# A change to a kernel

A Trainium2 kernel in Tile. Each change is traced through the code before it is run; then its result is given, and at the end why.

## The inputs

From the reference program:

~~~python
D_MODEL = 1024
BATCH = 1
SEQ = 512
DEPTH = 1
N_META = 16
SSM_WIDTH = D_MODEL // 2
SSM_GROUP = 16
SSM_GROUPS = SSM_WIDTH // SSM_GROUP
SSM_STATE = 64
MLSTM_WIDTH = D_MODEL // 2
MLSTM_HEADS = 4
MLSTM_HEAD_DIM = MLSTM_WIDTH // MLSTM_HEADS
MLSTM_CHUNK = 64
QK_CONV = 4
FFN_DIM = 2816
FFN_CONV = 3
NORM_EPS = 1e-6
PAD_LOG_INPUT_GATE = -1e4
IN_WIDTHS = (SSM_WIDTH, MLSTM_WIDTH, MLSTM_WIDTH, MLSTM_WIDTH, MLSTM_WIDTH, MLSTM_HEADS, MLSTM_HEADS, D_MODEL, D_MODEL)
IN_SPLITS = tuple(int(s) for s in np.cumsum(IN_WIDTHS)[:-1])
N_IN = int(sum(IN_WIDTHS))
HEAD_DIM = 64
N_HEADS = D_MODEL // HEAD_DIM
N_MOBA = N_HEADS // 4
N_FOX = (N_HEADS - N_MOBA) // 2
N_DIL = N_HEADS - N_MOBA - N_FOX
N_ALIBI = N_MOBA + N_DIL
MOBA_BLOCK = 256
MOBA_TOPK = 3
MOBA_QCHUNK = 32
FOX_QBLOCK = 128
DIL_PAIRS = ((128, 1), (512, 4), (2048, 16))
DIL_BLOCK = 128
D_FF = 4 * D_MODEL
QKV_COLS = 3 * D_MODEL
FOX_GATE_COLS = N_FOX * HEAD_DIM
W_MOBA = N_MOBA * HEAD_DIM
EPS = 1e-6
def setup_inputs(seed=0):
    out = dict(first_inputs(seed))
    for name, value in second_inputs(seed + 1).items():
        if name != "x":
            out[name + "_2"] = value
    return out
def setup_inputs(seed=0):
    import zlib
    import numpy as np
    out = dict(_drawn_inputs(seed))
    spreads = {}
    factors = {'g_mix_post': 3.292,
     'ssm_lambda_re': 8.0,
     'b_qk_conv': 4.444,
     'g_head_norm': 3.896,
     'g_ffn_pre': 3.214,
     'g_ffn_post': 4.757,
     'b_ffn_conv': 4.746,
     'attn_norm_2': 5.109,
     'b_forget_2': 3.489,
     'q_gain_2': 8.0,
     'k_gain_2': 8.0,
     'out_gain_2': 6.346,
     'mlp_norm_2': 4.356}
    for name, (base, spread) in spreads.items():
        noise = np.random.default_rng([zlib.crc32(name.encode()), seed]).standard_normal(out[name].shape)
        drawn = base * np.exp(spread * noise) if base else spread * noise
        out[name] = __import__('jax').numpy.asarray(drawn.astype(out[name].dtype))
    for name, factor in factors.items():
        out[name] = (out[name] * factor).astype(out[name].dtype)
    return out
~~~

## The kernel

This version passes the check below. Parts that the changes do not touch are left out, as marked.

~~~python
import math
from contextlib import ExitStack
import numpy as np
import concourse.bass as bass
import concourse.tile as tile
from concourse import mybir
from concourse._compat import with_exitstack
F = mybir.dt.float32
R = mybir.dt.float32r
I32 = mybir.dt.int32
AF = mybir.ActivationFunctionType
OP = mybir.AluOpType
PSUM = bass.MemoryType.PSUM
D = 1024
L = 528
S = 512
HF = 258
# ... lines 18 to 31 left out
def layout(i):
# ... lines 33 to 37 left out
    def cols(a):
# ... lines 39 to 82 left out
    o["wo1"] = tiles(i["w_out"][0])
# ... lines 84 to 100 left out
    mult = ((off <= 128).astype(int) + (off % 4 == 0) + (off % 16 == 0)) * (off >= 0)
# ... lines 102 to 108 left out
class Core:
    def __init__(self, tc, ctx, I, O, dbg=False):
        self.dbg = dbg
        self.wpx, self.wi = None, 0
        self.tc, self.nc, self.I, self.O, self.ctx = tc, tc.nc, I, O, ctx
        nc = tc.nc
        self.cp = ctx.enter_context(tc.tile_pool(name="const", bufs=1))
        self.wp = ctx.enter_context(tc.tile_pool(name="weights", bufs=2))
        self.xp = ctx.enter_context(tc.tile_pool(name="xn", bufs=1))
        self.sp = ctx.enter_context(tc.tile_pool(name="small", bufs=2))
        self.sp.tile([128, 8], F, name="pad", bufs=1)
        self.ones = self.cp.tile([128, 1], F, name="ones")
        nc.vector.memset(self.ones, 1.0)
        self.vec = self.cp.tile([128, NVEC], F, name="vec")
        nc.scalar.dma_start(self.vec, I["vec"])
        warm = self.cp.tile([128, 1], F, name="warm")
        nc.scalar.activation(warm, self.ones, AF.Square)
        self.idn = self.cp.tile([128, 128], F, name="idn")
        nc.gpsimd.memset(self.idn, 1.0)
        nc.gpsimd.affine_select(self.idn, self.idn, pattern=[[1, 128]], compare_op=OP.is_equal, fill=0.0,
                                base=0, channel_multiplier=-1)
        self.xh = self.xp.tile([128, 8, L], R, name="xh")
        self.xl = self.xp.tile([128, 8, L], R, name="xl")
        self.x2h, self.x2l = (x.rearrange("p k n -> p (k n)")[:, : 8 * S].rearrange("p (k n) -> p k n", n=S)
                              for x in (self.xh, self.xl))
    def v(self, name, c=0, n=1, p=128):
        b = VEC[name][0]
        return self.vec[:p, b + c : b + c + n]
    def split_w(self, src, n, eng=None, parts=None):
        nc = self.nc
        self.wi += 1
        wp = self.wpx if self.wpx is not None and self.wi % 2 else self.wp
        raw = self.wp.tile([128, 1024], F, name="wr", tag="wr", bufs=3)
        dst = raw[:, :n]
        nc.sync.dma_start(dst if len(src.shape) == 2 else dst.rearrange("p (m k) -> p m k", m=src.shape[1]), src)
        hi, lo = parts or (wp.tile([128, 1024], R, name=nm, tag=nm, bufs=2) for nm in ("wh", "wl"))
        nc.scalar.copy(hi[:, :n], raw[:, :n])
        (eng or nc.vector).tensor_sub(lo[:, :n], raw[:, :n], hi[:, :n].bitcast(F))
        return hi.rearrange("p (k m) -> p k m", m=128), lo.rearrange("p (k m) -> p k m", m=128)
    def mm3(self, outs, w, kt, xh, xl, first=True, last=True, order=None):
        hi, lo = w
        order = order or range(kt)
        for k in order:
            for t, (a, x) in enumerate(((hi, xh), (hi, xl), (lo, xh))):
                for p, o in enumerate(outs):
                    self.mm = self.nc.tensor.matmul(o, a[:, k, :], x(k, p), start=first and k == order[0] and t == 0,
                                                    stop=last and k == order[-1] and t == 2)
# ... lines 156 to 171 left out
    def tok_rstd(self, ps, acc, starts, scale=1.0 / D, spin=None):
        nc, n = self.nc, len(starts)
        for i, a in enumerate(acc):
            last = self.tok_sum(ps, a, starts, i == 0, i == len(acc) - 1)
            if spin is not None and spin[i]:
                self.spin(*spin[i], last)
        return self.tok_finish(ps, n, scale)
    def tok_sum(self, ps, a, starts, first, last):
        for j, s in enumerate(starts):
            ins = self.nc.tensor.matmul(ps[:, j : j + 1], a[:, s : s + 128], self.ones, start=first and j == 0,
                                        stop=last, skip_group_check=True)
        return ins
    def tok_finish(self, ps, n, scale=1.0 / D):
        nc = self.nc
        v = self.sp.tile([128, n], F, name="ms", tag=f"ms{n}")
        nc.vector.tensor_scalar(v, ps[:, :n], scale, EPS, op0=OP.mult, op1=OP.add)
        return self.rsqrt(v, n)
    def bcast_cols(self, cols, placed):
        for j, o in placed:
            ins = self.nc.tensor.transpose(o, cols[:, j : j + 1].to_broadcast([128, 128]), self.idn)
        return ins
    def spin(self, ps, n, after=None):
        with self.tc.issue_after(after.ins) if after is not None else ExitStack():
            for _ in range(n):
                self.nc.tensor.matmul(ps[:, :128], self.idn, self.idn, start=True, stop=True, skip_group_check=True)
    def exp_small(self, x, n):
# ... lines 198 to 203 left out
        nc.vector.tensor_scalar(k, xc, 1.4426950408889634, 12582912.0, op0=OP.mult, op1=OP.add)
        nc.vector.tensor_scalar_add(k, k, -12582912.0)
        r = t("ex_r")
        nc.vector.scalar_tensor_tensor(r, k, -0.693359375, xc, op0=OP.mult, op1=OP.add)
        nc.vector.scalar_tensor_tensor(r, k, 2.12194440e-4, r, op0=OP.mult, op1=OP.add)
        p = t("ex_p")
        nc.vector.tensor_scalar_mul(p, r, 1.0 / 5040)
        for c in (720, 120, 24, 6, 2, 1):
            nc.vector.scalar_tensor_tensor(p, p, 1.0 / c, r, op0=OP.add, op1=OP.mult)
        e = t("ex_e", I32)
        nc.vector.tensor_scalar(e, k, 127.0, 8388608.0, op0=OP.add, op1=OP.mult)
        o = t("ex_o")
        nc.vector.scalar_tensor_tensor(o, p, 1.0, e.bitcast(F), op0=OP.add, op1=OP.mult)
        return o
HEADTOK = (14, 270)
def mixer(c):
    nc, tc, I = c.nc, c.tc, c.I
    V, A, P = nc.vector, nc.scalar, nc.gpsimd
    xh, xl = c.xh, c.xl
    with ExitStack() as ctx:
# ... lines 224 to 226 left out
        for t, base in ((c.m4, 0), (c.mB, -112)):
            P.memset(t, 0.0)
            P.affine_select(t, t, pattern=[[1, 128]], compare_op=OP.is_ge, fill=NEG, base=base, channel_multiplier=-1)
        pd, pm = c.pd, c.pm
        def dense_ps():
            return pd.tile([128, 2, 512], F, name="d", tag="d")
        def misc():
            return pm.tile([128, 512], F, name="m", tag="m")
        hp = ctx.enter_context(tc.tile_pool(name="heads", bufs=1))
# ... lines 236 to 238 left out
        ssm = Ssm(c, hp, fs, misc, dr)
        with tc.tile_pool(name="xin", bufs=7, side="right") as xi:
            xts = []
            wgh = Mlstm.gate_weights(c, hp)
            for k in range(8):
                xt = xi.tile([128, L], F, name="xt")
                nc.sync.dma_start(xt, I["hT"][k])
                if k == 7:
                    w0 = c.split_w(I["w1"][0], 1024)
                xts.append(xt)
                A.activation(xh[:, k], xt, AF.Copy, scale=c.v("g_mix_pre", k))
                V.scalar_tensor_tensor(xl[:, k], xt, c.v("g_mix_pre", k), xh[:, k].bitcast(F),
                                       op0=OP.mult, op1=OP.subtract)
            parts = []
            for k in range(8):
                sq = xi.tile([128, L], F, name="sq", tag="sq" if k % 2 else f"acc{k}", bufs=2 if k % 2 else 1)
                A.activation(sq, xts[k], AF.Square)
                if k % 2:
                    V.tensor_add(parts[-1], parts[-1], sq)
                else:
                    parts.append(sq)
            cols = c.tok_rstd(misc(), parts, (0, 128, 256, 384, 400))
        rstd = mp.tile([128, L], F, name="rstd")
        rst2 = mp.tile([128, 2, HF], F, name="rst2")
        pa, pb = misc(), misc()
        c.bcast_cols(cols, [(0, pa[:, 0:128]), (1, pa[:, 128:256]), (2, pa[:, 256:384])])
        c.bcast_cols(cols, [(2, pb[:, 0:128]), (3, pb[:, 128:256]), (4, pb[:, 144:272])])
        A.copy(rstd[:, 0:256], pa[:, 0:256])
        A.copy(rstd[:, 256:528], pb[:, 0:272])
        A.copy(rst2[:, 0], pa[:, 14:272])
        A.copy(rst2[:, 1], pb[:, 14:272])
        rstd2v = rstd.rearrange("p (a b) -> p a b", a=2)
        def proj_full(idx, w=None):
            w = w or c.split_w(I["w1"][idx], 1024)
            ps = dense_ps()
            c.mm3([ps[:, 0, :264], ps[:, 1, :264]], w, 8,
                  lambda k, p: xh[:, k, 264 * p : 264 * p + 264], lambda k, p: xl[:, k, 264 * p : 264 * p + 264])
            return ps
        def proj_part(src, n=1024, a=None, b=None):
            w = c.split_w(src, n)
            ps = dense_ps()
            if a is None:
                fa = lambda k, p: xh[:, k, HEADTOK[p] : HEADTOK[p] + HF]
                fb = lambda k, p: xl[:, k, HEADTOK[p] : HEADTOK[p] + HF]
            else:
                fa, fb = (lambda k, p: a[:, k, p]), (lambda k, p: b[:, k, p])
            c.mm3([ps[:, 0, :HF], ps[:, 1, :HF]], w, n // 128, fa, fb)
            return ps
        fs2 = fctx.enter_context(tc.tile_pool(name="front2", bufs=1))
        ssm.fs2 = fs2
        ml = Mlstm(c, hp, misc, rstd, proj_full, proj_part, rst2)
# ... lines 290 to 292 left out
        coeffs, first, root = ssm.coeffs(), ml.proj(0), c.root
        for m in range(4):
            with tc.high_priority():
                w = c.split_w(I["w1"][m], 1024) if m else w0
# ... lines 297 to 306 left out
        for m in range(4):
            next(first, None)
# ... lines 309 to 315 left out
        first = ml.proj(1)
        ssm.kernel(0)
        ssm.kernel(1)
        ml.rows(fs2)
        for m in range(4):
            next(first, None)
# ... lines 322 to 330 left out
        for _ in first:
# ... lines 332 to 335 left out
        ybh = bp.tile([128, 4, 2, HF], R, name="ybh")
        ybl = bp.tile([128, 4, 2, HF], R, name="ybl")
        cctx = ctx.enter_context(ExitStack())
        ml.cp = cctx.enter_context(tc.tile_pool(name="core", bufs=1))
# ... lines 340 to 343 left out
        ya = hp.tile([128, 2, 4, 2, HF], R, name="ya", tag="A17")
        yah, yal = ya[:, 0], ya[:, 1]
        mgh = hp.tile([128, 8, 2, HF], R, name="mgh", tag="B18")
        mgl = [None] * 8
        def glu():
            yas = yield from ssm.back(yp)
            for m in range(4):
                for p in range(2):
                    t = yas[:, m, HEADTOK[p] : HEADTOK[p] + HF]
                    A.copy(yah[:, m, p], t)
                    V.tensor_sub(yal[:, m, p], t, yah[:, m, p].bitcast(F))
            yield
            for m in range(4):
                ps = proj_part(I["wglu"][m], 512, yah, yal)
                sg = yp.tile([128, 2, HF], F, name="sg", tag="sg", bufs=2)
                A.activation(sg, ps[:, :, :HF], AF.Sigmoid)
                for p, n in ((0, 256), (1, HF)):
                    t = yas[:, m, HEADTOK[p] : HEADTOK[p] + n]
                    V.tensor_mul(t, t, sg[:, p, :n])
                yield
            for m in range(4):
                for p in range(2):
                    t = yas[:, m, HEADTOK[p] : HEADTOK[p] + HF]
                    A.copy(yah[:, m, p], t)
                    V.tensor_sub(yal[:, m, p], t, yah[:, m, p].bitcast(F))
        def merge(m):
            sig = []
            for j in range(2):
                ps = proj_part(I["w1"][20 + 2 * m + j])
                own = m == 0 or m == 1 and j == 0
                sg = (gp if own else hp).tile([128, 2, HF], F, name=f"sg{j}", tag=f"sig{m}{j}" if own else "sig",
                                              bufs=1 if own else 7)
                V.tensor_mul(sg, ps[:, :, :HF], rst2)
                A.activation(sg, sg, AF.Sigmoid)
                sig.append(sg)
            yield
            for j, (a, b) in enumerate(((yah, yal), (ybh, ybl))):
                ps = proj_part(I["wab"][m, j], 512, a, b)
                V.tensor_mul(sig[j], ps[:, :, :HF], sig[j])
            P.tensor_add(sig[0], sig[0], sig[1])
            A.copy(mgh[:, m], sig[0])
            mgl[m] = hp.tile([128, 2, HF], R, name="mgl", tag="qkv", bufs=11)
            V.tensor_sub(mgl[m], sig[0], mgh[:, m].bitcast(F))
        side = glu()
        weave([ml.core(0, ybh, ybl), ml.proj(2)])
        weave([ml.core(1, ybh, ybl), ml.proj(3)])
        pipe = [merge(m) for m in range(8)]
        weave([ml.core(2, ybh, ybl)], side, pipe[:2], limit=3, skip=1)
        weave([ml.core(3, ybh, ybl)], side, pipe[2:4])
        for _ in side:
            pass
        for m in range(9):
            if 3 < m < 8:
                next(pipe[m])
            if m:
                for _ in pipe[m - 1]:
                    pass
        yctx.close()
        cctx.close()
        bctx.close()
        rp = c.ctx.enter_context(tc.tile_pool(name="resid", bufs=1, side="right"))
        c.x1 = y = rp.tile([128, 8, 2, HF], F, name="x1")
# ... lines 406 to 447 stand in the diff
    while live or once:
        for g in list(live):
            if next(g, live) is live:
                live.remove(g)
        skip -= 1
        if side is not None and limit > 0 and skip < 0:
            next(side, None)
            limit -= 1
# ... lines 456 to 469 stand in the diff
            sq = self.pool.tile([128, self.n], F, name="nsq", tag="nsq", bufs=2)
        c.nc.scalar.activation(sq if a == 1 else sq.rearrange("p (a b) -> p a b", a=a), y, AF.Square)
        if self.k == 0 or self.k >= self.count - self.direct:
            self.parts.append(sq)
        else:
# ... lines 475 to 482 stand in the diff
        starts = (0, 128, 256, 384) if n == 512 else (0, 128, 256, 384, 388)
        rs = outs() if callable(outs) else None
        first = outs[0] if rs is None else rs
        cols = c.tok_rstd(ps, self.parts, starts, scale, [(first, k) for k in spins[2 - len(self.parts) : 2]])
        if n == 512:
            last = c.bcast_cols(cols, [(j, first[:, 128 * j : 128 * j + 128]) for j in range(4)])
        else:
            c.bcast_cols(cols, [(0, first[:, 0:128]), (1, first[:, 128:256]), (2, first[:, 256:384])])
            last = c.bcast_cols(cols, [(j, outs[1][:, s - 256 : s - 128]) for j, s in ((2, 256), (3, 384), (4, 388))])
        if idle is not None:
# ... lines 493 to 500 stand in the diff
        if self.n == S:
            h, l = (t[:, k].rearrange("p (a b) -> p a b", a=2)[:, a] for t in (c.x2h, c.x2l))
        else:
            h, l = (t[:, k].rearrange("p (a b) -> p a b", a=2)[:, a, :HF] for t in (c.xh, c.xl))
        nc.scalar.activation(h, x[:, a], AF.Copy, scale=c.v(self.g, k))
        nc.vector.scalar_tensor_tensor(l, x[:, a], c.v(self.g, k), h.bitcast(F), op0=OP.mult, op1=OP.subtract)
    def split(self, k, x):
        self.part(k, x)
        self.add(x, 2)
    def finish(self, ps, starts):
        return self.c.tok_rstd(ps, self.parts, starts)
class Ssm:
    def __init__(self, c, pool, front, misc, dram):
        self.c, self.ss, self.misc, self.dr = c, front, misc, dram
        self.hp = pool
        ss = front
        self.rb = ss.tile([128, 2, G, GH], F, name="ssm_b", tag="t4", bufs=2)
        self.rc = ss.tile([128, 2, G, GH], F, name="ssm_c")
        self.CA = pool.tile([128, G, 9, GH], F, name="CA", tag="B18")
        self.X = pool.tile([128, 2, G, NCH], F, name="X", tag="A17")
        self.Yi = pool.tile([128, G, NCH], F, name="Yi")
        self.AR = pool.tile([128, 2, 2, G], F, name="AR")
        self.U, self.ws, self.tm = {}, {}, {}
    def pads(self):
        ss, dram = self.ss, self.dr
        z = ss.tile([GH, 8, 112], F, name="z", tag="t4", bufs=2)
        self.c.nc.vector.memset(z, 0.0)
        self.kd = []
        for i in range(4):
            kd = dram.tile([GH, 8, 240], F, name="kd", tag=f"kd{i}", bufs=1)
            self.c.nc.scalar.dma_start(kd[:, :, :112], z)
            self.kd.append(kd)
    def load(self):
        nc, I = self.c.nc, self.c.I
        nc.sync.dma_start(self.rb.rearrange("p a g h -> p a (g h)"), I["ssm"][:, 0:2])
        nc.sync.dma_start(self.rc.rearrange("p a g h -> p a (g h)"), I["ssm"][:, 2:4])
    def t32(self, nm, n=G, dt=F):
        return self.ss.tile([128, n], dt, name=nm, tag=f"sm{n}", bufs=13)
    def coeffs(self):
        c, nc, ss = self.c, self.c.nc, self.ss
        V, A = nc.vector, nc.scalar
# ... lines 542 to 550 left out
        V.tensor_scalar(k, th, 1.0 / (2 * math.pi), 12582912.0, op0=OP.mult, op1=OP.add)
# ... lines 552 to 555 left out
        V.scalar_tensor_tensor(r, k, -c1, th, op0=OP.mult, op1=OP.add)
        V.scalar_tensor_tensor(r, k, -c2, r, op0=OP.mult, op1=OP.add)
        V.scalar_tensor_tensor(r, k, -c3, r, op0=OP.mult, op1=OP.add)
# ... lines 559 to 571 left out
        for lo, n in ((1, 1), (2, 2), (4, 4)):
            br = pr[:, lo : lo + 1].to_broadcast([128, n, G]) if n > 1 else pr[:, lo : lo + 1]
            bi = pi[:, lo : lo + 1].to_broadcast([128, n, G]) if n > 1 else pi[:, lo : lo + 1]
            xr, xi = pr[:, 1 : 1 + n], pi[:, 1 : 1 + n]
            yr, yi = pr[:, lo + 1 : lo + 1 + n], pi[:, lo + 1 : lo + 1 + n]
            m1 = ss.tile([128, 4, G], F, name="m1", tag="cm", bufs=2)
            V.tensor_mul(yr, xr, br)
# ... lines 579 to 581 left out
            V.tensor_mul(yi, xr, bi)
# ... lines 583 to 622 left out
    def powers(self):
        V = self.c.nc.vector
        t = self.fs2.tile([128, 2, 9, G], F, name="cpow", tag="ws", bufs=2)
# ... lines 626 to 628 left out
    def table(self, eng, out, tmp, x1, x2, p1, p2, gs, e0, ne):
# ... lines 630 to 633 left out
        def pb(p):
            return p[:, e0 : e0 + ne, gs : gs + n].rearrange("p e g -> p g e").unsqueeze(3).to_broadcast(shp)
        eng.tensor_tensor(tmp, xb(x2), pb(p2), op=OP.mult)
        eng.tensor_tensor(out, xb(x1), pb(p1), op=OP.mult)
        eng.tensor_tensor(out, out, tmp, op=OP.add)
    def load_u(self, m, u):
        nc = self.c.nc
        U = self.U[m] = self.hp.tile([128, 8, NCH], F, name="U", tag="qkv", bufs=11)
# ... lines 642 to 644 left out
    def prep(self, m):
        c, nc, ss, misc = self.c, self.c.nc, self.ss, self.misc
        V, A = nc.vector, nc.scalar
# ... lines 648 to 651 left out
        ws = self.fs2.tile([128, 8, 128], F, name="ws", tag="ws", bufs=2)
        for q in range(2):
            ps = misc()
# ... lines 655 to 657 left out
            A.copy(ws[:, 4 * q : 4 * q + 4].rearrange("p g m -> p (g m)"), ps)
        self.ws[m] = ws
    def inputs(self, m):
        c, nc, misc = self.c, self.c.nc, self.misc
        A = nc.scalar
        gs, U, ws = 8 * m, self.U[m], self.ws[m]
        for q in range(2):
            ps = misc()
            for j in range(4):
                nc.tensor.matmul(ps[:, NCH * j : NCH * j + NCH], ws[:, 4 * q + j], U[:, 4 * q + j],
                                 start=True, stop=True)
            g0 = gs + 4 * q
            A.copy(self.X[:, 0, g0 : g0 + 4].rearrange("p g c -> p (g c)"), ps[:, : 4 * NCH])
# ... lines 671 to 676 left out
    def kernel(self, m):
        c, nc, ss, misc = self.c, self.c.nc, self.ss, self.misc
        V, A, P = nc.vector, nc.scalar, nc.gpsimd
        gs = 8 * m
        U = self.U[m]
# ... lines 682 to 684 left out
        for q in range(2):
            ps = misc()
# ... lines 687 to 689 left out
            A.copy(kt[:, 4 * q : 4 * q + 4].rearrange("p g x -> p (g x)"), ps[:GH])
# ... lines 691 to 699 left out
    def intra(self, m):
        nc, misc, A = self.c.nc, self.misc, self.c.nc.scalar
        gs, U, tm = 8 * m, self.U[m], self.tm.pop(m)
        for q in range(2):
            ps = misc()
# ... lines 705 to 707 left out
            A.copy(self.Yi[:, gs + 4 * q : gs + 4 * q + 4].rearrange("p g c -> p (g c)"), ps[:, : 4 * NCH])
    def recur(self):
        P, X = self.c.nc.gpsimd, self.X
        for k in range(1, NCH - 1):
            a = self.hp.tile([128, 2, 2, G], F, name="ra", tag="ra", bufs=2)
            b = self.hp.tile([128, 2, G], F, name="rb", tag="rb", bufs=2)
            P.tensor_tensor(a, self.AR, X[:, :, :, k - 1].unsqueeze(1).to_broadcast([128, 2, 2, G]), op=OP.mult)
            P.tensor_tensor(b, a[:, 0], a[:, 1, ::-1], op=OP.add)
            P.tensor_tensor(X[:, :, :, k], X[:, :, :, k], b, op=OP.add)
    def back(self, yp):
        c, nc, misc = self.c, self.c.nc, self.misc
        V, A = nc.vector, nc.scalar
# ... lines 720 to 740 left out
class Mlstm:
# ... lines 742 to 744 left out
    def __init__(self, c, pool, misc, rstd, proj_full, proj_part, rst2):
        self.c, self.hd, self.misc, self.rstd, self.rst2 = c, pool, misc, rstd, rst2
        self.proj_full, self.proj_part = proj_full, proj_part
        self.ready = {}
    @staticmethod
    def gate_weights(c, hd):
        nc = c.nc
        V, A = nc.vector, nc.scalar
        raw = hd.tile([128, 8, 8], F, name="wgr")
        nc.scalar.dma_start(raw.rearrange("p k m -> p (k m)"), c.I["wg"])
        hi = c.wp.tile([128, 8, 128], R, name="wgh", tag="wh", bufs=2)
        V.memset(hi.bitcast(F), 0.0)
        for d, s in ((0, 4), (32, 0)):
            A.copy(hi[:, :, d : d + 4], raw[:, :, s : s + 4])
            V.tensor_sub(hi[:, :, 64 + d : 68 + d], raw[:, :, s : s + 4], hi[:, :, d : d + 4].bitcast(F))
        return hi
    def gates(self):
        c, nc, hd, misc = self.c, self.c.nc, self.hd, self.misc
        V, A, P = nc.vector, nc.scalar, nc.gpsimd
        hi = self.wgh
        pg = misc(), misc()
        for k in range(8):
            for x in (c.xh, c.xl):
                for p in range(2):
                    nc.tensor.matmul(pg[p][:, :264], hi[:, k], x[:, k, 264 * p : 264 * p + 264],
                                     start=k == 0 and x is c.xh, stop=k == 7 and x is c.xl)
        self.f = f = hd.tile([4, L], F, name="f", tag="qkv", bufs=11)
        self.li = li = hd.tile([4, L], F, name="li", tag="qkv", bufs=11)
        for r, d in ((f, 0), (li, 32)):
            for p in range(2):
                rv = r[:, 264 * p : 264 * p + 264]
                A.copy(rv, pg[p][64 + d : 68 + d, :264])
                with c.tc.issue_after(c.root.ins):
                    V.tensor_add(rv, rv, pg[p][d : d + 4, :264])
    def rows(self, fs2):
        c, nc, hd, misc = self.c, self.c.nc, self.hd, self.misc
        V, A, P = nc.vector, nc.scalar, nc.gpsimd
        def row(nm):
            return hd.tile([4, L], F, name=nm, tag="h2", bufs=3)
        f, li = (fs2.tile([4, L], F, name=nm, tag="sa", bufs=2) for nm in ("f2", "li2"))
        V.tensor_mul(f, self.f, self.rstd[0:4])
        V.tensor_mul(li, self.li, self.rstd[0:4])
        V.tensor_scalar_add(f, f, c.v("bg_f", 0, 1, 4))
        V.tensor_scalar_add(li, li, c.v("bg_i", 0, 1, 4))
        lf = c_log_sigmoid(c, row, f, L)
        B = hd.tile([4, L], F, name="B", tag="qkv", bufs=11)
        V.tensor_tensor_scan(B, lf, lf, 0.0, op0=OP.add, op1=OP.bypass)
        V.tensor_sub(li, li, B)
        cm = hd.tile([4, L], F, name="cm")
        V.tensor_tensor_scan(cm, li, li, 0.0, op0=OP.max, op1=OP.max)
        V.tensor_add(B, B, cm)
        V.tensor_scalar_mul(cm, cm, -1.0)
        self.nM = cm
        ps = misc()
        for i in range(5):
            s = self.SS[i]
            n = min(128, L - s)
            nc.tensor.transpose(ps[:n, 4 * i : 4 * i + 4], li[:, s : s + n], c.idn[:4, :4])
            t = self.TS[i]
            nc.tensor.transpose(ps[:, 32 + 4 * i : 36 + 4 * i], B[:, t : t + 128], c.idn[:4, :4])
        self.Ac = hd.tile([128, 5, 4], F, name="Ac")
        acf = self.Ac.rearrange("p i h -> p (i h)")
        A.copy(acf[:, :16], ps[:, :16])
        A.copy(acf[:16, 16:20], ps[:16, 16:20])
        self.em = hd.tile([128, 5, 4], F, name="em")
        A.activation(self.em.rearrange("p i h -> p (i h)"), ps[:, 32:52], AF.Exp, scale=-1.0)
# ... lines 811 to 815 left out
    def conv(self, ps, ch, out):
        c, nc, hd = self.c, self.c.nc, self.hd
        V, A, P = nc.vector, nc.scalar, nc.gpsimd
# ... lines 819 to 824 left out
        for i in (2, 1, 0):
            V.scalar_tensor_tensor(y, cv[:, i : i + L], c.v("w_qk", 4 * ch + i), y, op0=OP.mult, op1=OP.add)
        A.activation(out, y, AF.Silu)
    def proj(self, h):
        c, nc, hd = self.c, self.c.nc, self.hd
        V, A = nc.vector, nc.scalar
# ... lines 831 to 836 left out
        ps = self.proj_full(6 + 4 * h)
# ... lines 838 to 841 left out
        ps = self.proj_part(c.I["w1"][7 + 4 * h])
        sg = hd.tile([128, 2, HF], F, name="so", tag="sig", bufs=7)
        self.last = V.tensor_mul(sg, ps[:, :, :HF], self.rst2)
        A.activation(sg, sg, AF.Sigmoid)
        self.ready[h] = (q, k, v, sg)
    def core(self, h, ybh, ybl):
        c, nc, hd, cp, misc = self.c, self.c.nc, self.hd, self.cp, self.misc
        V, A = nc.vector, nc.scalar
        q, k, v, sg = self.ready[h]
        Vt = self.Vt
        pa, pb = misc(), misc()
        for i in range(4):
            nc.tensor.transpose(pa[:, 128 * i : 128 * i + 128], v[:, 128 * i : 128 * i + 128], c.idn)
        nc.tensor.transpose(pb[:16, :128], v[:, 512:528], c.idn)
        A.copy(Vt[:, 0:4, 0:128], pa.rearrange("p (i m) -> p i m", m=128))
        A.copy(Vt[:16, 4, 0:128], pb[:16, :128])
# ... lines 858 to 860 left out
        pa, pb = misc(), misc()
        nc.tensor.matmul(pa, row, self.nM[:, :512], start=True, stop=True)
        nc.tensor.matmul(pb[:, :128], row, self.nM[:, 400:528], start=True, stop=True)
        A.copy(nb[:, :512], pa)
        A.copy(nb[:, 512:], pb[:, 112:128])
        V.tensor_add(nm[:, :512].rearrange("p (a b) -> p a b", a=4), pa.rearrange("p (a b) -> p a b", a=4),
                     self.m4.unsqueeze(1).to_broadcast([128, 4, 128]))
        V.tensor_add(nm[:16, 512:], pb[:16, :128], self.mB)
# ... lines 869 to 871 left out
        for i in range(5):
# ... lines 873 to 879 left out
            for a, b in (((0, 264), (264, 528)) if i == 0 else ((0, w),)):
                ps = misc()
# ... lines 882 to 887 left out
        na, nb2 = misc(), misc()
# ... lines 889 to 903 left out
        r = hd.tile([128, 5], F, name="rr", tag="c5", bufs=8)
# ... lines 905 to 910 left out
        V.tensor_scalar(w2, w2, 1.0 / 128, EPS, op0=OP.mult, op1=OP.add)
# ... lines 912 to 917 left out
        pa, pb = misc(), misc()
        for o, j in ((pa[:, 0:128], 0), (pa[:, 128:256], 1), (pa[:, 256:384], 2), (pb[:, 0:128], 2),
                     (pb[:, 128:256], 3), (pb[:, 144:272], 4)):
            nc.tensor.transpose(o, hb[:, j], c.idn)
        for p, t in enumerate((pa, pb)):
            V.scalar_tensor_tensor(sg[:, p], t[:, 14:272], c.v("g_head", h), sg[:, p], op0=OP.mult, op1=OP.mult)
        A.copy(ybh[:, h], sg)
        V.tensor_sub(ybl[:, h], sg, ybh[:, h].bitcast(F))
def c_log_sigmoid(c, row, f, n):
    V, A = c.nc.vector, c.nc.scalar
    e, w = row("ls_e"), row("ls_w")
    V.scalar_tensor_tensor(e, f, -1.0, f, op0=OP.mult, op1=OP.min)
    A.activation(e, e, AF.Exp)
    V.tensor_scalar_add(w, e, 1.0)
    V.scalar_tensor_tensor(e, w, -1.0, e, op0=OP.add, op1=OP.subtract)
    A.activation(w, w, AF.Ln)
    V.tensor_sub(w, w, e)
    V.scalar_tensor_tensor(e, f, 0.0, w, op0=OP.min, op1=OP.subtract)
    return e
def res(c, m):
    return c.x1[:, m, :, 2:HF]
def res_update(c, pool, m, y, g, rs, pre):
    V, P = c.nc.vector, c.nc.gpsimd
    t = pool.tile([128, S], F, name="ru", tag="ru", bufs=2)
    tv, x = t.rearrange("p (a b) -> p a b", a=2), res(c, m)
    if m == 0:
        for a in range(2):
            s = slice(256 * a, 256 * a + 256)
            V.scalar_tensor_tensor(t[:, s], y[:, s], c.v(g, m), rs[:, s], op0=OP.mult, op1=OP.mult)
            V.tensor_add(x[:, a], x[:, a], tv[:, a])
            pre.part(m, x, slice(a, a + 1))
        pre.add(x, 2)
        return
# ... lines 951 to 956 stand in the diff
    def inner(x):
        return lambda k, p: x[:, k].rearrange("p (a b) -> p a b", a=2)[:, :, 2:HF]
    w = c.split_w(c.I["wgu"][f, 0], 1024)
    g = c.pd.tile([128, 2, 512], F, name="fg", tag="d")
    c.mm3([g[:, 0, :HF], g[:, 1, :HF]], w, 8, half(c.xh), half(c.xl))
    w = c.split_w(c.I["wgu"][f, 1], 1024)
    u = c.pm.tile([128, 512], F, name="fm", tag="m")
    c.mm3([u.rearrange("p (a b) -> p a b", a=2)], w, 8, inner(c.xh), inner(c.xl))
    return g, u
def ffn(c, rr):
    nc, tc, I = c.nc, c.tc, c.I
    V, A, P = nc.vector, nc.scalar, nc.gpsimd
    xh, xl = c.xh, c.xl
    with ExitStack() as ctx:
        fp = ctx.enter_context(tc.tile_pool(name="ffn", bufs=2))
        pd, pm = c.pd, c.pm
        ah = fp.tile([128, 11, S], R, name="ah", bufs=1)
        al = fp.tile([128, 11, S], R, name="al", bufs=1)
        y = fp.tile([128, 8, S], F, name="fy", bufs=1)
        post = PostNorm(c, fp, S)
        for ch in range(2):
            for j in range(11):
                f = 11 * ch + j
                if f == 2:
                    with c.tc.issue_after(c.root.ins):
                        ps, up = ffn_products(c, f)
                else:
                    ps, up = c.first[f] if f < 2 else ffn_products(c, f)
                gs = fp.tile([128, 2, HF], F, name="gs")
                V.tensor_mul(gs, ps[:, :, :HF], rr)
                a = fp.tile([128, 2, 256], F, name="ga")
                A.activation(a, gs[:, :, 2:HF], AF.Identity, scale=c.v("w_fc", 3 * f + 2), bias=c.v("b_fc", f))
                for i in (1, 0):
                    V.scalar_tensor_tensor(a, gs[:, :, i : i + 256], c.v("w_fc", 3 * f + i), a,
                                           op0=OP.mult, op1=OP.add)
                A.activation(a, a, AF.Gelu_apprx_tanh)
                t = fp.tile([128, 2, 256], F, name="gt")
                V.tensor_mul(t, up.rearrange("p (a b) -> p a b", a=2), rr[:, :, 2:])
                P.tensor_mul(t, t, a)
                tf = t.rearrange("p a b -> p (a b)")
                A.copy(ah[:, j], tf)
                V.tensor_sub(al[:, j], tf, ah[:, j].bitcast(F))
            for m in range(8):
                ps = pm.tile([128, 512], F, name="fm", tag="m")
                for k0, kn in ((0, 8), (8, 3)):
                    w = c.split_w(I["wd1"][ch, m][:, 128 * k0 : 128 * (k0 + kn)], 128 * kn)
                    c.mm3([ps], w, kn, lambda k, p: ah[:, k0 + k], lambda k, p: al[:, k0 + k],
                          first=k0 == 0, last=k0 == 8)
                if ch == 0:
                    A.copy(y[:, m], ps)
                else:
                    V.tensor_add(y[:, m], y[:, m], ps)
                    post.add(y[:, m])
        rs = pm.tile([128, 512], F, name="fm", tag="m")
        post.finish(pm.tile([128, 512], F, name="fm", tag="m"), [rs], spins=(4, 8, 10),
                    idle=pm.tile([128, 512], F, name="fm", tag="m"))
        pre = PreNorm(c, fp, S, "attn_norm", 0)
        for m in range(8):
            res_update(c, fp, m, y[:, m], "g_ffn_post", rs, pre)
        cols = pre.finish(pm.tile([128, 512], F, name="fm", tag="m"), (0, 128, 256, 384))
        keep_rstd(c, cols, pm.tile([128, 512], F, name="fm", tag="m"))
def keep_rstd(c, cols, ps):
    V, A = c.nc.vector, c.nc.scalar
    c.rcol = c.cp.tile([128, 4], F, name="rcol")
    c.rcol2 = c.cp.tile([128, 4], F, name="rcol2")
    V.tensor_copy(c.rcol, cols)
    V.tensor_mul(c.rcol2, cols, cols)
    c.rrow = c.xp.tile([128, S], F, name="rrow", tag="rrow")
    c.bcast_cols(cols, [(j, ps[:, 128 * j : 128 * j + 128]) for j in range(4)])
    A.copy(c.rrow, ps)
def attn(c):
    nc, tc, I = c.nc, c.tc, c.I
    V, A, P = nc.vector, nc.scalar, nc.gpsimd
    xh, xl = c.x2h, c.x2l
    with ExitStack() as ctx:
        ap = ctx.enter_context(tc.tile_pool(name="attn", bufs=2))
        pd = c.pd
        po_ = c.po
        pm = ctx.enter_context(tc.tile_pool(name="apm", bufs=2, space=PSUM))
        def dense():
            return pd.tile([128, 512], F, name="ad", tag="ad")
        def scores():
            return pm.tile([128, 512], F, name="as", tag="as", bufs=2)
        def turned():
            return pm.tile([128, 512], F, name="at", tag="at", bufs=2)
# ... lines 1042 to 1047 left out
        P.memset(maskb, 0.0)
        P.affine_select(maskb, maskb, pattern=[[-1, 128]], compare_op=OP.is_ge, fill=NEG, base=0,
# ... lines 1050 to 1053 left out
        def tokproj(src, pss):
            for kk in range(2):
                hi, lo = (x.rearrange("p k m -> p (k m)").rearrange("p (k m) -> p k m", m=256)
                          for x in c.split_w(src[:, 1024 * kk : 1024 * kk + 1024], 1024, None))
                for k4 in range(4):
                    k = 4 * kk + k4
                    for tt in range(4):
                        o = pss[tt // 2][:, 256 * (tt % 2) : 256 * (tt % 2) + 256]
                        for i, (x, w) in enumerate(((xh, hi), (xl, hi), (xh, lo))):
# ... lines 1063 to 1068 left out
        def values(ch):
            pss = [dense(), dense()]
            yield from tokproj(I["wqkv"][ch, 2], pss)
# ... lines 1072 to 1079 left out
        def qk(ch, s):
            pss = [dense(), dense()]
            yield from tokproj(I["wqkv"][ch, s], pss)
            ms = c.sp.tile([128, 16], F, name="qms", tag="qms")
            o = ap.tile([128, 4, 256], F, name="qn", tag="qn", bufs=3)
            for b in range(2):
                A.copy(o[:, 2 * b : 2 * b + 2].rearrange("p a b -> p (a b)"), pss[b])
                sq = ap.tile([128, S], F, name="sq", tag="nsq", bufs=2).rearrange("p (a b) -> p a b", b=64)
                ov = o[:, 2 * b : 2 * b + 2].rearrange("p t (h d) -> p (t h) d", d=64)
                A.activation(sq.rearrange("p a b -> p (a b)"), pss[b], AF.Square)
                V.tensor_reduce(ms[:, 8 * b : 8 * b + 8], sq, axis=mybir.AxisListType.X, op=OP.add)
# ... lines 1091 to 1093 left out
            V.tensor_scalar(w, w, 1.0 / 64, EPS, op0=OP.mult, op1=OP.add)
# ... lines 1095 to 1097 left out
            for b in range(2):
                ov = o[:, 2 * b : 2 * b + 2].rearrange("p t (h d) -> p (t h) d", d=64)
                P.tensor_mul(ov, ov, ms[:, 8 * b : 8 * b + 8].unsqueeze(2).to_broadcast([128, 8, 64]))
# ... lines 1101 to 1103 left out
        def stacks(pair):
# ... lines 1105 to 1110 left out
            for e in range(2):
                me, ot = (slice(0, 64), slice(64, 128)) if e == 0 else (slice(64, 128), slice(0, 64))
# ... lines 1113 to 1128 left out
        def softmax(h):
# ... lines 1130 to 1134 left out
            else:
                nc.sync.dma_start(tab, I["tab"][h if h < 4 else h - 6])
# ... lines 1137 to 1139 left out
            for tiles_ in ((3,), (0, 2), (1,)):
                ps, e = scores(), 0
                for i in tiles_:
# ... lines 1143 to 1151 left out
                    V.tensor_tensor_reduce(out=p[:, off[i] : off[i] + n], in0=ps[:, b:e], in1=t, scale=1.0,
                                           scalar=-3e38, op0=OP.add, op1=OP.max, accum_out=mx[:, i : i + 1])
# ... lines 1154 to 1159 left out
            for i in range(4):
                pi = p[:, off[i] : off[i] + 128 * (i + 1)]
                P.tensor_scalar(pi, pi, den[:, i : i + 1], 1.0, op0=OP.mult, op1=OP.mult)
            prob[h] = p
            yield
        def mix(h):
# ... lines 1166 to 1169 left out
            for tiles_ in ((0,), (1, 3), (2,)):
                pt, e = turned(), 0
                for j in tiles_:
                    for i in range(j, 4):
                        nc.tensor.transpose(pt[:, e : e + 128], p[:, off[i] + 128 * j : off[i] + 128 * j + 128], c.idn)
                        e += 128
                ph = ap.tile([128, S], R, name="ph", tag="ph", bufs=2)
                first = tiles_ == (0,)
                pl = ap.tile([128, S], R, name="pl", tag="pl0" if first else "pl", bufs=1 if first else 2)
                A.copy(ph[:, :e], pt[:, :e])
                V.tensor_sub(pl[:, :e], pt[:, :e], ph[:, :e].bitcast(F))
# ... lines 1181 to 1201 left out
        def parts(b, n):
# ... lines 1203 to 1206 left out
        norms, rows = {}, {}
# ... lines 1208 to 1222 left out
        def row(b):
            rs = norms.pop(b).finish(turned(), turned, 1.0 / (128 * group(b)[1]), (6 if b == 2 else 0, 0, 0))
            rows[b] = (c.xp.tile([128, S], F, name="orow", tag="rrow") if b == 2 else
# ... lines 1226 to 1236 left out
        def out_parts(b, count, step):
            for m in range(8):
                if m % count == 0:
                    ws = out_weights(m, count, b)
# ... lines 1241 to 1245 left out
        def slices(ps, w, kt, a, b, step, order=None):
# ... lines 1247 to 1332 left out
        for _ in fill:
            pass
        pre = PreNorm(c, ap, S, "mlp_norm", 0)
# ... lines 1336 to 1342 left out
        ws = []
# ... lines 1344 to 1355 left out
        c.first = [up_product(c, j, pss[j], early[j] if j < len(early) else None) for j in range(4)]
        with tc.high_priority():
            cols = pre.finish(turned(), (0, 128, 256, 384))
            keep_rstd(c, cols, turned())
def up_product(c, j, ps, parts=None):
# ... lines 1361 to 1363 left out
def mlp(c):
    nc, tc, I = c.nc, c.tc, c.I
    V, A, P = nc.vector, nc.scalar, nc.gpsimd
    xh, xl = c.xh, c.xl
    with ExitStack() as ctx:
        fp = ctx.enter_context(tc.tile_pool(name="mlp", bufs=3))
        c.wpx, c.wi = ctx.enter_context(tc.tile_pool(name="mweights", bufs=2)), 0
        pm = ctx.enter_context(tc.tile_pool(name="mpd", bufs=4, space=PSUM))
        count = iter(range(1000))
# ... lines 1373 to 1378 left out
        for ch in range(2):
# ... lines 1380 to 1390 left out
            for m in range(8):
                ps = dense()
                pieces = ((0, 512),) if ch == 0 or m < 7 else ((0, 256), (256, 512))
                ws = []
# ... lines 1395 to 1409 left out
def build(ctx, tc, I, O, dbg=False, stages=3):
    c = Core(tc, ctx, I, O, dbg)
    with ExitStack() as c.fctx:
        c.pd = c.fctx.enter_context(tc.tile_pool(name="pd", bufs=2, space=PSUM))
        c.pm = c.fctx.enter_context(tc.tile_pool(name="pm", bufs=4, space=PSUM))
        rr = mixer(c)
# ... lines 1416 to 1421 left out
    with tc.tile_pool(name="apd", bufs=3, space=PSUM) as c.pd, tc.tile_pool(name="apo", bufs=1, space=PSUM) as c.po:
        attn(c)
        mlp(c)
def kernel(**inputs):
# ... lines 1426 to 1429 left out
    I = {k: nc.dram_tensor(f"in_{k}_dram", v.shape, F, kind="ExternalInput").ap() for k, v in arrays.items()}
    O = {"out": nc.dram_tensor("out_0_dram", OUT_SHAPE, F, kind="ExternalOutput").ap()}
# ... lines 1432 to 1436 left out
~~~

## The check

Each version is built for the chip and then run in the instruction-level simulator with its race detector on. The run must end, and the outputs must be finite and agree with the reference within bounds. A version can fail by a data race, a semaphore race, a deadlock, NaN or inf, wrong values, a read of memory that it has not written, or a refusal by the build. The simulator fills memory that was never written with NaN and refuses most reads of bytes that still belong to an earlier tile. Tile gives a tile its slot at its first write; tiles of one tag take their slots in the order in which the code first writes them, while other ready work may be reordered; a deadlock over slots is found when the kernel is built. The race detector takes semaphore waits and drains, with what follows from them, as order. Queue order serves between TensorE's matmuls and transposes, except in the row-tile case below; on another engine it does not order a compute instruction's write after an earlier compute instruction's read, whatever the distance. It also counts as data races, when nothing orders them, two engines on one PSUM bank and 32-partition quadrant, reads included; two matmuls from different row tiles of one tiling mode into one bank and quadrant; and two Pool instructions in which different Q7 cores both read or both write the same 16 partitions, the cores being counted from each operand's start partition. A wait on an engine's compute instruction covers its earlier compute instructions. Most reads of SBUF or PSUM bytes last written under another tensor's name are refused, padding included.

## Change 1, to the kernel above

~~~diff
--- before.py
+++ after.py
@@ -406,42 +406,51 @@
         rp.tile([128, 72], F, name="rpad")
         c.wpx = c.fctx.enter_context(tc.tile_pool(name="fweights", bufs=2, side="right"))
         op = ctx.enter_context(tc.tile_pool(name="merge", bufs=2))
-        post = PostNorm(c, op, 2 * HF)
+        rr = c.xp.tile([128, 2, HF], F, name="ffn_rstd", tag="rrow")
+        pre = [PreNorm(c, op, HF, "g_ffn_pre", 0, f"b{p}") for p in range(2)]
+        thirds = (0, 128, HF - 128)
+        def spread(cols):
+            ps = misc()
+            c.bcast_cols(cols, [(j, ps[:, s : s + 128]) for j, s in enumerate(thirds)])
+            return ps[:, :HF]
+        def project(p, post, m):
+            w = c.split_w(I["wo1"][m], 1024)
+            ps = dense_ps()[:, 0, :HF]
+            c.mm3([ps], w, 8, lambda k, _: mgh[:, k, p], lambda k, _: mgl[k][:, p])
+            A.copy(y[:, m, p], ps)
+            post.add(y[:, m, p])
+        def residual(p, rs, m):
+            xr = op.tile([128, HF], F, name="xr", tag="xr", bufs=4)
+            nc.sync.dma_start(xr, I["hT"][m][:, HEADTOK[p] : HEADTOK[p] + HF])
+            t = op.tile([128, HF], F, name="pt", tag="pt", bufs=2)
+            V.scalar_tensor_tensor(t, y[:, m, p], c.v("g_mix_post", m), rs, op0=OP.mult, op1=OP.mult)
+            V.tensor_add(y[:, m, p], t, xr)
+            pre[p].part(m, y[:, m], slice(p, p + 1))
+            pre[p].add(y[:, m, p])
+        def rows(p):
+            with tc.high_priority():
+                A.copy(rr[:, p], spread(pre[p].finish(misc(), thirds)))
+        post = [PostNorm(c, op, HF, tag=f"a{p}") for p in range(2)]
         for m in range(8):
-            w = c.split_w(I["wo1"][m], 1024)
-            ps = dense_ps()
-            c.mm3([ps[:, 0, :HF], ps[:, 1, :HF]], w, 8, lambda k, p: mgh[:, k, p], lambda k, p: mgl[k][:, p])
-            A.copy(y[:, m], ps[:, :, :HF])
-            post.add(y[:, m].rearrange("p a b -> p (a b)"))
-        pa, pb = misc(), misc()
-        post.finish(misc(), [pa, pb], spins=(4, 8, 6), idle=misc())
-        pre = PreNorm(c, op, 2 * HF, "g_ffn_pre", 0)
-        for m in range(8):
-            xr = op.tile([128, 2, HF], F, name="xr", tag="xr", bufs=4)
-            for p in range(2):
-                nc.sync.dma_start(xr[:, p], I["hT"][m][:, HEADTOK[p] : HEADTOK[p] + HF])
-            t = op.tile([128, 2, HF], F, name="pt", tag="pt", bufs=2)
-            for p, ps in enumerate((pa, pb)):
-                V.scalar_tensor_tensor(t[:, p], y[:, m, p], c.v("g_mix_post", m), ps[:, 2 * p : 2 * p + HF],
-                                       op0=OP.mult, op1=OP.mult)
-                if m == 0:
-                    V.tensor_add(y[:, m, p], t[:, p], xr[:, p])
-                    pre.part(m, y[:, m], slice(p, p + 1))
-            if m == 0:
-                pre.add(y[:, m], 2)
-            else:
-                (P if m % 2 else V).tensor_add(y[:, m], t, xr)
-                pre.split(m, y[:, m])
-        c.first = [ffn_products(c, f) for f in range(2)]
-        with tc.high_priority():
-            ffn_rstd = pre.finish(misc(), (0, 128, 256, 384, 388))
-            rr = c.xp.tile([128, 2, HF], F, name="ffn_rstd", tag="rrow")
-            pa, pb = misc(), misc()
-            c.bcast_cols(ffn_rstd, [(0, pa[:, 0:128]), (1, pa[:, 128:256]), (2, pa[:, 256:384])])
-            c.bcast_cols(ffn_rstd, [(2, pb[:, 0:128]), (3, pb[:, 128:256]), (4, pb[:, 132:260])])
-            rf = rr.rearrange("p a b -> p (a b)")
-            A.copy(rf[:, 0:256], pa[:, 0:256])
-            A.copy(rf[:, 256:516], pb[:, 0:260])
+            project(0, post[0], m)
+        project(1, post[1], 0)
+        rs = spread(c.tok_rstd(misc(), post[0].parts, thirds))
+        for m in range(1, 8):
+            project(1, post[1], m)
+            residual(0, rs, m - 1)
+        residual(0, rs, 7)
+        rs = spread(c.tok_rstd(misc(), post[1].parts, thirds))
+        rows(0)
+        ws = [[c.split_w(I["wgu"][f, j], 1024) for j in range(2)] for f in range(2)]
+        c.first = [(c.pd.tile([128, 2, 512], F, name="fg", tag="d"), c.pm.tile([128, 512], F, name="fm", tag="m"))
+                   for f in range(2)]
+        for p in range(2):
+            if p:
+                for m in range(8):
+                    residual(1, rs, m)
+            for f in range(2):
+                ffn_half(c, ws[f], c.first[f], p)
+        rows(1)
     return rr
 def weave(gens, side=None, once=(), limit=99, skip=0):
     live, once = list(gens), list(once)
@@ -456,14 +465,14 @@
         if once:
             next(once.pop(0))
 class SumSq:
-    def __init__(self, c, pool, n, count, eng=None, direct=1):
+    def __init__(self, c, pool, n, count, eng=None, direct=1, tag=""):
         self.c, self.pool, self.n, self.count, self.k, self.direct = c, pool, n, count, 0, direct
         self.eng = eng or c.nc.gpsimd
-        self.parts = []
+        self.parts, self.tag = [], tag
     def add(self, y, a=1):
         c = self.c
         if self.k == 0:
-            sq = self.pool.tile([128, self.n], F, name="nacc", tag="nacc", bufs=1)
+            sq = self.pool.tile([128, self.n], F, name="nacc", tag=f"nacc{self.tag}", bufs=1)
         elif self.direct > 1 and self.k >= self.count - self.direct:
             sq = self.pool.tile([128, self.n], F, name="ndir", tag="tab", bufs=3)
         else:
@@ -475,8 +484,8 @@
             self.eng.tensor_add(self.parts[0], self.parts[0], sq)
         self.k += 1
 class PostNorm(SumSq):
-    def __init__(self, c, pool, n, count=8, eng=None, direct=1):
-        super().__init__(c, pool, n, count, eng, direct)
+    def __init__(self, c, pool, n, count=8, eng=None, direct=1, tag=""):
+        super().__init__(c, pool, n, count, eng, direct, tag)
     def finish(self, ps, outs, scale=1.0 / D, spins=(0, 0, 0), idle=None):
         c = self.c
         n = self.n
@@ -493,8 +502,8 @@
             c.spin(idle, spins[2], last)
         return first
 class PreNorm(SumSq):
-    def __init__(self, c, pool, n, g, direct=1):
-        super().__init__(c, pool, n, 8, direct=direct)
+    def __init__(self, c, pool, n, g, direct=1, tag=""):
+        super().__init__(c, pool, n, 8, direct=direct, tag=tag)
         self.g = g
     def part(self, k, x, a=slice(0, 2)):
         c, nc = self.c, self.c.nc
@@ -951,6 +960,11 @@
     V.scalar_tensor_tensor(t, y, c.v(g, m), rs, op0=OP.mult, op1=OP.mult)
     P.tensor_add(x, x, tv)
     pre.split(m, x)
+def ffn_half(c, ws, outs, p):
+    def moving(x, b):
+        return lambda k, _: x[:, k, 264 * p + b : 264 * p + HF]
+    c.mm3([outs[0][:, p, :HF]], ws[0], 8, moving(c.xh, 0), moving(c.xl, 0))
+    c.mm3([outs[1][:, 256 * p : 256 * p + 256]], ws[1], 8, moving(c.xh, 2), moving(c.xl, 2))
 def ffn_products(c, f):
     def half(x):
         return lambda k, p: x[:, k, 264 * p : 264 * p + HF]
~~~

### Trace

1. The diff in order.
 - Mixer tail: the projection runs per half `p`, with tiles `[:, 0, :HF]` from tag "d". `rr` (tag "rrow") is named early. There are two `PreNorm` and two `PostNorm` of width 258, and `xr`, `pt` become `[128, HF]`. `spread` and `rows` use tag "m".
 - `c.first` is made of two "d" and two "m" tiles, filled in halves by `ffn_half`. Four weight splits stay held in `ws`. All spins of this norm go.
 - `SumSq`, `PostNorm`, `PreNorm` gain a `tag` suffix for "nacc". `ffn_half` is new.

2. Signatures. `PreNorm(c, op, HF, "g_ffn_pre", 0, f"b{p}")` gives direct 0, tag "b0"/"b1". `PostNorm(c, op, HF, tag=...)` gives count 8, direct 1. The default tag is "", so other callers keep "nacc". The accumulators become nacca0, nacca1, naccb0, naccb1, one use each.

3. Space in `op`. Before: nacc 1, nsq 2, xr 4, pt 2, nine tiles of 2064 bytes, 18576. After: nacc 4, nsq 2, xr 4, pt 2, twelve of 1032 (a little more with padding), about 12.4 KB. The pool shrinks. `self.sp` gains tag "ms3" and perhaps scratch in the unprinted `rsqrt`; three floats per partition make this tiny.

4. Projection numbers. For p=0, m=0, `c.mm3([ps], w, 8, lambda k, _: mgh[:, k, p], lambda k, _: mgl[k][:, p])`: output [128,258], moving [128,258], k 0..7. The lambda ignores mm3's own index and takes the closure's `p`, which is the argument of `project`; mm3 finishes inside that call. The output lies in the first bank of a "d" tile. `A.copy(y[:, m, p], ps)` writes 258 columns, and m=7, p=1 is the last block. Every `y` element is written before its square and its residual. `mgl` tiles are now read until project(1,7), and `hp` stays open until `ctx` ends.

5. Does the last square of post[0] survive? post[0].parts is nacca0 plus the k=7 nsq. Then `project(1, post[1], 0)` has k=0 and takes nacca1, not nsq. `tok_rstd` reads the parts before the next nsq is requested in project(1,1). For post[1], k=7 takes one nsq slot; residual(0,rs,6) and residual(0,rs,7) each request an nsq before `tok_rstd(misc(), post[1].parts, thirds)` is written in the code. One slot is held by the part, while the other frees after the Pool add of residual 6. If the held slot were the one wanted, its reader is a matmul that depends only on post[1] and a free "m" slot, never on residual 7. No cycle forms.

6. Reduction and spread. `thirds = (0, 128, 130)`. `tok_sum` reads a[:, 0:128], [128:256], [130:258] of a 258-wide tile: in bounds. The start flag is on i=0, j=0 only. By the Trainium skill's PSUM page that clears the bank's bits, so columns 1 and 2 overwrite on their first matmul and the second part adds. With pre, one part gives i=0 as both first and last. `spread` writes ps[:, 0:128], [128:256], [130:258]; columns 130..255 are written twice with values for the same tokens, each by a non-accumulating transpose. All 258 columns read are written, under the one tile, in queue order on TensorE. Local column c of half p matches `rs` against y[:, m, p]: right token in both halves.

7. Residual. For p=0, m=0: xr comes from hT tokens 14..271; t = y·g·rs has one PSUM input; `V.tensor_add(y[:, m, p], t, xr)`. Then `pre[p].part(m, y[:, m], slice(p, p + 1))`: n=258 is not S, so h is xh[:, m] viewed (2,264), block p, first 258, shape [128,1,258], matching x[:, a]. For p=1, m=7 it is columns 264..521. `pre[p].add(y[:, m, p])` squares 258 into 258. Are old `xh` readers finished? Those are merge projections, tracked by tile and traced earlier.

8. `ffn_half`, p=0: x[:, k, 0:258] and [2:258]; p=1: [264:522] and [266:522]. Lengths 258 and 256 fit `outs[0][:, p, :HF]` and `outs[1][:, 256*p : 256*p+256]`. These are the columns the old `half` and `inner` views took. Every column read is written by `part` for all eight k of that half: residual(0) ends before p=0, and the `if p:` loop runs residual(1) before p=1.

9. Does the p=1 start in the up tile harm the p=0 result? Both halves share one bank, so the first matmul for p=1 clears the bits of columns 0..255 too. That group has already ended with stop at k=7, t=2, and clearing touches bits, not data. Nothing adds to 0..255 later. The p=1 columns overwrite and then accumulate. The gate tile uses separate banks. ffn reads the tiles after both halves, so no reader meets a matmul in the bank.

10. "m" slots, four. First writes run: T1, S1 (rs for half 0), T2, S2 (rs for half 1), T3, S3 (rows 0), fm0, fm1, T4, S4. S1 ends at residual(0,rs,7); S2 at residual(1,rs,7). When T3 and S3 are live, S2 is too: three. When fm0 and fm1 are written, S2 remains and T3, S3 finish on their own. T4 depends on residual(1), after which S2 is free; fm0, fm1, T4, S4 make exactly four. `high_priority` does not alter the order of first writes within a tag. "d": sixteen projections, each freed by its copy and square chain, then fg0 and fg1 in the two slots. No wait loops back.

11. Weights. `wpx` exists, so consecutive `wi` alternate pools. The four splits of `ws` put two wh/wl pairs in each of two pools with two slots. All four can be live; no other split comes until ffn's f=2, whose slots free after the p=1 matmuls, and these depend only on residual(1). Raw tag "wr" frees after copy and subtraction. `ws[f]` is ordered gate, up, as `ffn_half` uses it.

12. `rr`. `A.copy(rr[:, p], ...)` writes 258 per half, both before ffn's `V.tensor_mul(gs, ps[:, :, :HF], rr)`. Tag "rrow" is used the same way, and `keep_rstd` comes later. `c.root` is set in unprinted lines; rows(1) is still the last root before f=2, where `issue_after` points backward.

13. Removed spins wrote only idle columns of unread or later overwritten tiles; no wait that matters goes with them. The removed Pool adds on odd m become Vector adds, legal in SBUF.

14. Weighing. No certain fault stands. The riskiest access is the second-half start in the shared up bank, closed by the first group's having ended and by bits alone being cleared; next is the exact fit of four "m" slots, closed by S2's last read in residual(1,rs,7) before T4 can start. The remaining doubt lies in the unprinted `rsqrt` and builder space. The forecast is a pass.

Verdict before the run: it passes the check (chance of passing: 87 in 100).

### Result

The version passed the check. It also gave the right result on a Trainium2 chip.

## Why change 1 passed

A near version deadlocked:

~~~text
DeadlockException: Deadlock detected!
Tile nacc_4876 (needed by I-4877, InstActivation from kernel.py::480) is waiting for a slot of tag 'nacc' (without tag= or offset=, a tile's tag is its name) of pool 'merge' (bufs=1); all of that tag's slots are held by nacc_4804.
Tile nsq_5000 (needed by I-5001, InstActivation from kernel.py::480) is waiting for a slot of tag 'nsq' (without tag= or offset=, a tile's tag is its name) of pool 'merge' (bufs=2); all of that tag's slots are held by nsq_4920, nsq_4965.
[cut]
~~~

From that version to this one:

~~~diff
--- before.py
+++ after.py
@@ -408,5 +408,5 @@
         op = ctx.enter_context(tc.tile_pool(name="merge", bufs=2))
         rr = c.xp.tile([128, 2, HF], F, name="ffn_rstd", tag="rrow")
-        pre = [PreNorm(c, op, HF, "g_ffn_pre", 0) for p in range(2)]
+        pre = [PreNorm(c, op, HF, "g_ffn_pre", 0, f"b{p}") for p in range(2)]
         thirds = (0, 128, HF - 128)
         def spread(cols):
@@ -431,5 +431,5 @@
             with tc.high_priority():
                 A.copy(rr[:, p], spread(pre[p].finish(misc(), thirds)))
-        post = [PostNorm(c, op, HF) for p in range(2)]
+        post = [PostNorm(c, op, HF, tag=f"a{p}") for p in range(2)]
         for m in range(8):
             project(0, post[0], m)
@@ -466,12 +466,12 @@
             next(once.pop(0))
 class SumSq:
-    def __init__(self, c, pool, n, count, eng=None, direct=1):
+    def __init__(self, c, pool, n, count, eng=None, direct=1, tag=""):
         self.c, self.pool, self.n, self.count, self.k, self.direct = c, pool, n, count, 0, direct
         self.eng = eng or c.nc.gpsimd
-        self.parts = []
+        self.parts, self.tag = [], tag
     def add(self, y, a=1):
         c = self.c
         if self.k == 0:
-            sq = self.pool.tile([128, self.n], F, name="nacc", tag="nacc", bufs=1)
+            sq = self.pool.tile([128, self.n], F, name="nacc", tag=f"nacc{self.tag}", bufs=1)
         elif self.direct > 1 and self.k >= self.count - self.direct:
             sq = self.pool.tile([128, self.n], F, name="ndir", tag="tab", bufs=3)
@@ -485,6 +485,6 @@
         self.k += 1
 class PostNorm(SumSq):
-    def __init__(self, c, pool, n, count=8, eng=None, direct=1):
-        super().__init__(c, pool, n, count, eng, direct)
+    def __init__(self, c, pool, n, count=8, eng=None, direct=1, tag=""):
+        super().__init__(c, pool, n, count, eng, direct, tag)
     def finish(self, ps, outs, scale=1.0 / D, spins=(0, 0, 0), idle=None):
         c = self.c
@@ -503,6 +503,6 @@
         return first
 class PreNorm(SumSq):
-    def __init__(self, c, pool, n, g, direct=1):
-        super().__init__(c, pool, n, 8, direct=direct)
+    def __init__(self, c, pool, n, g, direct=1, tag=""):
+        super().__init__(c, pool, n, 8, direct=direct, tag=tag)
         self.g = g
     def part(self, k, x, a=slice(0, 2)):
~~~

The easiest place to break is the loop that runs `project(1, post[1], m)` and then `residual(0, rs, m - 1)`. The post sum of half 1 is open from `project(1, post[1], 0)` until `tok_rstd(misc(), post[1].parts, thirds)`, and the pre sum of half 0 opens inside that span, in `residual(0, rs, 0)`. Both accumulators are live at once. `tag=f"nacc{self.tag}"`, with `f"a{p}"` and `f"b{p}"`, gives each its own slot.

Without the suffix both share 'nacc' with bufs=1. The message has nacc_4876 waiting on nacc_4804, likely the pre sum of half 0 behind the post sum of half 1. It also has nsq_5000 waiting on nsq_4920 and nsq_4965. By the id spacing these are likely the squares of `residual(0, rs, 1)` and `residual(0, rs, 2)`, whose adds need the missing accumulator. nsq_5000 is then likely the square of `project(1, post[1], 4)`, which the post sum needs before it can be released. That closes the cycle.

The rule is that a slot passes on only after the old tile's last access, and tiles of one tag are first written in code order. It comes from the stated check and the message. With separate tags the residual squares are added and their 'nsq' slots return.

The trace in hindsight. The forecast was right. Step 2, with step 5, came nearest: "nacca0, nacca1, naccb0, naccb1, one use each". It never stated that post[1] and pre[0] overlap, and step 14 ranked other accesses as riskiest.

Step 7 does not show its "traced earlier": no earlier step goes through the old readers of `xh`. Step 10 is false in "each freed by its copy and square chain": `A.copy(y[:, m, p], ps)` alone reads the PSUM tile, and the square reads `y`.

Step 12 rested on left-out lines for `c.root`, and step 14 left `rsqrt` open. The pass settles both for this build and run, together with the four "m" slots and the shared up bank.

To carry over. When a change interleaves two running sums that used to follow each other, list the live span of each accumulator and check that overlapping ones do not share a one-slot tag, also counting the scratch slots held by adds that wait for an accumulator.
